# A change to a kernel

A Trainium2 kernel in raw Bass. Each change is traced through the code before it is run; then its result is given, and at the end why.

## The inputs

From the reference program:

~~~python
D_MODEL = 1024
BATCH = 1
SEQ = 512
DEPTH = 2
N_A_LAYERS = DEPTH // 2
N_B_LAYERS = DEPTH - N_A_LAYERS
HEAD_DIM = 64
SB_HEADS = D_MODEL // HEAD_DIM
NSA_HEADS = D_MODEL // HEAD_DIM
NSA_KV_GROUPS = 4
NSA_HPG = NSA_HEADS // NSA_KV_GROUPS
CMP_LEN = 32
CMP_STRIDE = 16
CMP_HIDDEN = 256
SEL_LEN = 64
SEL_TOPK = 16
WINDOW = 512
D_FF = 4 * D_MODEL
ROPE_THETA = 500000.0
ROT_DIM = HEAD_DIM // 4
Q_BLOCK = 128
NORM_EPS = 1e-5
NEG = -1e30
FORCED_SCORE = 1e6
DEPTH_2 = 1
MIX_WIDTH = D_MODEL
SWA_Q_HEADS = 8
SWA_KV_HEADS = 2
SWA_GROUP = SWA_Q_HEADS // SWA_KV_HEADS
WINDOW_2 = 128
BLOCK = 128
DIFF_HEADS = 4
DIFF_VDIM = 2 * HEAD_DIM
SWA_Q_COLS = SWA_Q_HEADS * HEAD_DIM
SWA_KV_COLS = SWA_KV_HEADS * HEAD_DIM
DIFF_QK_COLS = DIFF_HEADS * 2 * HEAD_DIM
DIFF_V_COLS = DIFF_HEADS * DIFF_VDIM
IN_COLS = SWA_Q_COLS + 2 * SWA_KV_COLS + 2 * DIFF_QK_COLS + DIFF_V_COLS
SWA_OUT = SWA_Q_HEADS * HEAD_DIM
DIFF_OUT = DIFF_HEADS * DIFF_VDIM
MEM_LEN = 256
CROSS_HEADS = 4
def setup_inputs(seed=0):
    out = dict(first_inputs(seed))
    for name, value in second_inputs(seed + 1).items():
        if name != "x":
            out[name + "_2"] = value
    return out
def setup_inputs(seed=0):
    import zlib
    import numpy as np
    out = dict(_drawn_inputs(seed))
    spreads = {}
    factors = {'kv_norm': 8.0,
     'nsa_gate_b': 4.53,
     'g_mix_2': 4.641,
     'sinks_2': 8.0,
     'lambda_q1_2': 6.379,
     'lambda_k1_2': 4.569,
     'lambda_k2_2': 4.039,
     'g_diff_2': 5.433,
     'g_cross_2': 8.0,
     'g_mem_2': 8.0,
     'g_mlp_2': 10.011,
     'g_final_2': 8.33}
    for name, (base, spread) in spreads.items():
        noise = np.random.default_rng([zlib.crc32(name.encode()), seed]).standard_normal(out[name].shape)
        drawn = base * np.exp(spread * noise) if base else spread * noise
        out[name] = __import__('jax').numpy.asarray(drawn.astype(out[name].dtype))
    for name, factor in factors.items():
        out[name] = (out[name] * factor).astype(out[name].dtype)
    return out
~~~

## The kernel

This version passes the check below. Parts that the changes do not touch are left out, as marked.

~~~python
import concourse.bass as bass
from concourse import mybir
from concourse.alu_op_type import AluOpType as ALU
from contextlib import ExitStack
import numpy as np
F32 = mybir.dt.float32
F32R = mybir.dt.float32r
I32 = mybir.dt.int32
ACT = mybir.ActivationFunctionType
AXL = mybir.AxisListType
P = 128
S = 512
# ... lines 13 to 16 left out
HD = 64
# ... lines 18 to 20 left out
NCP = 32
EPS = 1e-5
NEG = -1e30
BIG = 3e38
TWO_PI = 6.283185307179586
TP1 = 6.28125
TP2 = float(np.float32(np.round((TWO_PI - TP1) * 2.0 ** 20) / 2.0 ** 20))
TP3 = float(np.float32(TWO_PI - TP1 - TP2))
PI_SAFE = 3.1415925
MAGIC = 12582912.0
LAM_INIT = 0.2
STAGES = [("sb_qkv", 12), ("sb_o", 4), ("mlp0", 32), ("kv", 15), ("nsa_o", 4),
          ("mlp1", 32), ("in", 9), ("out", 4), ("ckv", 8), ("cq", 4), ("co", 4), ("mlp2", 32)]
FIRST = {}
NBLK = 0
for _name, _n in STAGES:
    FIRST[_name] = NBLK
    NBLK += _n
KEYS = FIRST["kv"]
VALUES = (KEYS + 4, KEYS + 6)
SQUEEZE = ((KEYS + 5, KEYS + 7), (KEYS + 10, KEYS + 12))
GATE = KEYS + 8
QUERIES = (KEYS + 9, KEYS + 11, KEYS + 13, KEYS + 14)
GAINED = [KEYS, KEYS + 1, KEYS + 2, KEYS + 3, VALUES[0], VALUES[1], GATE, *QUERIES]
GAINS = ["mix0", "mlp0", "kv", "mix1", "mlp1", "final1", "mix2", "mem", "cross", "mlp2", "final2"]
LATE_PARTS = (((4, 6), (5, 6), (6, 6), (0, 7)), ((1, 7), (2, 7), (3, 7), (4, 7)), ((5, 7), (6, 7), (7, 6), (7, 7)))
def build_program(nc, dram, out):
    b = FIRST
    with ExitStack() as ctx:
        base = [(nc.sbuf_base + 63) // 64 * 64]
        def place(name, shape, dt=F32, at=None):
            size = 4 * int(np.prod(shape[1:]))
            size = (size + 31) // 32 * 32
            if at is None:
                at = base[0]
                base[0] += size
            return nc.alloc_sbuf_tensor_at(name, shape, dt, offset=at)
        def sem(name):
            return ctx.enter_context(nc.semaphore(name))
        KB = 1024
        x = place("x_res", [P, KT, S])
        HOFF = base[0]
        h_hi = place("h_hi", [P, KT, S], F32R)
        h_lo = place("h_lo", [P, KT, S], F32R)
        w_raw = place("w_raw", [P, 2, KT, BLK])
        w_hi = place("w_hi", [P, 2, KT, BLK], F32R)
        w_lo = place("w_lo", [P, 2, KT, BLK], F32R)
        OOFF = base[0]
        o_hi = place("o_hi", [P, KT, S], F32R)
        o_lo = place("o_lo", [P, KT, S], F32R)
        AOFF = base[0]
        base[0] += 48 * KB
        NOFF = base[0]
        nrm = place("nrm", [P, 2, S])
        rstd = place("rstd", [P, S])
# ... lines 76 to 82 stand in the diff
        stick_mask = place("stick_mask", [P, 2, 2, 5 * P], at=XOFF)
        m_causal = place("m_causal", [P, S])
        m_swa = place("m_swa", [P, 2 * P])
        m_cmp = place("m_cmp", [P, QT, NCP])
        ident = place("ident", [P, P])
        ones = place("ones", [P, P])
        cosT = place("cosT", [P, S])
        sinT = place("sinT", [P, S])
        gain = place("gain", [P, len(GAINS), KT])
        gate_b = place("gate_b", [P, 48])
        sinks = place("sinks", [P, 8])
        nsink = place("nsink", [P, 8])
        cpos = place("cpos", [P, 2, 16])
        w2c = place("w2c", [P, 2, 2, HD])
        anyv = place("anyv", [P, 4])
        invf = place("invf", [P, 1])
        gdiff = place("gdiff", [P, 1])
        neglam = place("neglam", [P, 1])
        x_max, x_bias, x_sum, x_rcp = (place("x_" + n, [P, 4, QT]) for n in ("max", "bias", "sum", "rcp"))
        n_min, n_sum, n_rcp = (place("n_" + n, [P, 4, 2, 2]) for n in ("min", "sum", "rcp"))
        eps_c = place("eps_c", [P, 2])
        rcol = place("rcol", [P, QT])
        gain12 = place("gain12", [P, KT])
        hid_buf = place("hid_buf", [P, 2, S], at=NOFF)
        lamw = place("lamw", [P, 4, HD], at=AOFF + 32 * KB)
        lams = place("lams", [P, 8], at=AOFF + 34 * KB)
        lamp = place("lamp", [P, HD], at=AOFF + 35 * KB)
        assert base[0] <= nc.sbuf_usable_end, (base[0], nc.sbuf_usable_end)
        sb_qk = place("sb_qk", [P, 16, S], at=AOFF)
        v_sb = place("v_sb", [P, QT, 2 * S], at=AOFF + 32 * KB)
        step_raw = place("step_raw", [P, KT, S], at=OOFF + 16 * KB)
        left = place("left", [P, 3, 2, 5 * P], at=HOFF)
        leftT = place("leftT", [P, 2, 2, 5 * P], at=HOFF + 15 * KB)
        scaled_rows = place("scaled_rows", [P, 2, S], at=NOFF)
        tok_raw = place("tok_raw", [P, 4, 4, BLK], at=AOFF)
        tok_lo = place("tok_lo", [P, 4, 4, BLK], F32R, at=AOFF)
        tok_hi = place("tok_hi", [P, 4, 4, BLK], F32R, at=AOFF + 16 * KB)
        sum_raw = place("sum_raw", [P, 4, 4, P], at=AOFF + 32 * KB)
        sum_lo = place("sum_lo", [P, 4, 4, P], F32R, at=AOFF + 32 * KB)
        sum_hi = place("sum_hi", [P, 4, 4, P], F32R, at=AOFF + 40 * KB)
        warm = place("warm", [P, S], F32R, at=AOFF)
        first_product = place("first_product", [P, BLK], at=XOFF)
        sq2 = place("sq2", [P, S], at=XOFF + 2 * KB)
        e_cmp = place("e_cmp", [P, 2, 4, S], at=AOFF)
        kv_nat = place("kv_nat", [P, 8, S], at=AOFF + 16 * KB)
        b_raw = place("b_raw", [P, 16, 4, NCMP], at=AOFF + 40 * KB)
        k_slc = place("k_slc", [P, 4, S], at=AOFF + 32 * KB)
        k_win = place("k_win", [P, 4, S], at=AOFF + 40 * KB)
        q_plain = place("q_plain", [P, KT, S], at=AOFF)
        q_rot = place("q_rot", [P, KT, S], at=AOFF + 16 * KB)
        n_probs = place("n_probs", [P, 4, 2, 5 * P], at=HOFF)
        n_early = place("n_early", [P, 2, 2, 5 * P], at=OOFF + 6 * KB + 1024)
        n_probsT = place("n_probsT", [P, 2, 2, 5 * P], at=HOFF + 20 * KB)
# ... lines 136 to 141 stand in the diff
        turned_near = place("turned_near", [P, 2, S], at=NOFF)
        turned_far = place("turned_far", [P, 6, S], at=OOFF + 20 * KB)
        turned_keys = place("turned_keys", [P, 4, S], at=AOFF + 8 * KB)
        angle = place("angle", [P, 2, S], at=OOFF + 26 * KB)
        rope_i = place("rope_i", [P, S], I32, at=OOFF + 30 * KB)
        swapped = place("swapped", [P, 8, S], at=OOFF)
        inp = place("inp", [P, 13, S], at=AOFF)
        va = place("va", [P, QT, P], at=AOFF + 26 * KB)
        vd = place("vd", [P, QT, 512], at=AOFF + 28 * KB)
        ka_dup = place("ka_dup", [P, 2, S], at=AOFF + 36 * KB)
        od = place("od", [P, 4, S], at=AOFF + 40 * KB)
        va_T = place("va_T", [P, S], at=AOFF + 40 * KB)
        f_early = place("f_early", [P, 2, 2, 5 * P], at=OOFF + 16 * KB)
        f_probs = place("f_probs", [P, 4, 2, 5 * P], at=HOFF)
        f_probsT = place("f_probsT", [P, 2, 2, S], at=HOFF + 20 * KB)
        d_sq = place("d_sq", [P, S], at=XOFF)
        f_min, f_nm, f_sink, f_sum, f_rcp = (place("f_" + n, [P, 4, 2, 2], at=XOFF + (4 + i) * KB)
                                             for i, n in enumerate(("min", "nm", "sink", "sum", "rcp")))
        d_sum = place("d_sum", [P, 4, QT], at=XOFF + 9 * KB)
        q_hi = place("q_hi", [P, KT, S], F32R, at=AOFF)
        mk_hi = place("mk_hi", [P, KT, MEM], F32R, at=AOFF + 16 * KB)
        q_raw = place("q_raw", [P, KT, S], at=OOFF)
        q_lo = place("q_lo", [P, KT, S], F32R, at=OOFF)
        mk_raw = place("mk_raw", [P, 4, 4, MEM], at=OOFF + 16 * KB)
        mk_lo = place("mk_lo", [P, 4, 4, MEM], F32R, at=OOFF + 16 * KB)
        c_v = place("c_v", [P, 2, D], at=AOFF + 24 * KB)
        mem = place("mem_in", [P, KT, MEM], at=AOFF + 32 * KB)
        m_lo = place("m_lo", [P, KT, MEM], F32R, at=AOFF + 4 * KB)
        m_hi = place("m_hi", [P, KT, MEM], F32R, at=AOFF + 40 * KB)
        x_probs = place("x_probs", [P, 2, QT, MEM], at=AOFF + 32 * KB)
        x_probsT = place("x_probsT", [P, 2, 2, S], at=AOFF + 40 * KB)
        x_turned_hi = place("x_turned_hi", [P, 2, 2, S], F32R, at=AOFF + 40 * KB)
        x_turned_lo = place("x_turned_lo", [P, 2, 2, S], F32R, at=XOFF)
        macc = place("macc", [P, MEM], at=AOFF)
        msq = place("msq", [P, MEM], at=AOFF + 2 * KB)
        mrstd = place("mrstd", [P, MEM], at=AOFF + KB)
        ps = ctx.enter_context(nc.psum_tensor("ps", [P, 8, S], F32))
        flat = ps[:, :, :].rearrange("p a b -> p (a b)")
        raw_landed = [sem("raw_landed0"), sem("raw_landed1")]
        hi_ready, split_ready = sem("hi_ready"), sem("split_ready")
        tile_done, tile_free = sem("tile_done"), sem("tile_free")
        x_landed = [sem("x_landed%d" % i) for i in range(4)]
        w_landed = [sem("w_landed%d" % i) for i in range(3)]
        wf_hi, wf_lo, sums_landed = sem("wf_hi"), sem("wf_lo"), sem("sums_landed")
        first_landed, const_landed, mem_landed, pos_landed = sem("first_landed"), sem("const_landed"), sem("mem_landed"), sem("pos_landed")
        out_stored, shifted, dup_k, dup_a = sem("out_stored"), sem("shifted"), sem("dup_k"), sem("dup_a")
        sq_ready, acc_ready, sum_done = sem("sq_ready"), sem("acc_ready"), sem("sum_done")
        std_ready, rstd_ready = sem("std_ready"), sem("rstd_ready")
        mem_hi, mem_split, mem_squared, mem_added, final1_ready = (sem(n) for n in (
            "mem_hi", "mem_split", "mem_squared", "mem_added", "final1_ready"))
        rstd_copied, xg_ready, xp_ready = (sem(n) for n in ("rstd_copied", "xg_ready", "xp_ready"))
        hhi_ready, h_ready, xn_ready = sem("hhi_ready"), sem("h_ready"), sem("xn_ready")
        hid_y, hid_hi, hid_ready, hid_scaled = sem("hid_y"), sem("hid_hi"), sem("hid_ready"), sem("hid_scaled")
        tok_made, tok_gained, tok_high, tok_ready = sem("tok_made"), sem("tok_gained"), sem("tok_high"), sem("tok_ready")
        sums_made, sums_high, plain_high, plain_ready = sem("sums_made"), sem("sums_high"), sem("plain_high"), sem("plain_ready")
        product_done, product_copied, product_added = sem("product_done"), sem("product_copied"), sem("product_added")
        warm_ready = sem("warm_ready")
        late_done, late_free = sem("late_done"), sem("late_free")
        k_mask, k_s, k_left, k_scan, k_scaled, k_step, k_shi, k_slo, k_t, k_c, k_pv, k_hi, k_lo = (sem("k_" + n) for n in (
            "mask", "s", "left", "scan", "scaled", "step", "shi", "slo", "t", "c", "pv", "hi", "lo"))
        inputs_high, inputs_low = sem("inputs_high"), sem("inputs_low")
        c_s, c_mx, c_nm, c_p, c_rc, c_pn, c_t, c_c0, c_c1, c_pv, c_ohi, c_olo = (sem("x_" + n) for n in (
            "s", "mx", "nm", "p", "rc", "pn", "t", "c0", "c1", "pv", "ohi", "olo"))
        n_s, n_mx, n_nm, n_p, n_rc, n_pn, n_pv, n_ohi, n_olo = (sem("n_" + n) for n in (
            "s", "mx", "nm", "p", "rc", "pn", "pv", "ohi", "olo"))
# ... lines 207 to 213 stand in the diff
        trig_v, trig_a = sem("trig_v"), sem("trig_a")
        r_swapped, r_sines, r_cosines, r_turned = sem("r_swapped"), sem("r_sines"), sem("r_cosines"), sem("r_turned")
        f_s, f_mx, f_low, f_bias, f_snk, f_p, f_den, f_rc, f_scaled, f_a, f_t, f_c0, f_c1, f_pv, f_hi, f_lo = (sem("f_" + n) for n in (
            "s", "mx", "low", "bias", "snk", "p", "den", "rc", "scaled", "a", "t", "c0", "c1", "pv", "hi", "lo"))
        va_turned, va_ready = sem("va_turned"), sem("va_ready")
        d_od, d_squared, d_summed, d_log, d_rstd, d_scaled, d_turned, d_hi, d_lo = (sem("d_" + n) for n in (
            "od", "squared", "summed", "log", "rstd", "scaled", "turned", "hi", "lo"))
        def wait(eng, s, value):
            if not isinstance(value, int) or value > 0:
                eng.wait_ge(s, value)
        def f32(ap):
            return ap.bitcast(F32)
        def span(start, n):
            return bass.ds(start, n) if not isinstance(start, int) else slice(start, start + n)
        def norm(first, splits, squares, parts):
            return dict(first=first, splits=splits, squares=squares, parts=parts)
        sq, acc, acc2 = nrm[:, 0, :], nrm[:, 1, :], rstd[:, :]
        g_of = lambda name: gain[:, GAINS.index(name), :]
        x_split = lambda g: (x, S, g, h_hi, h_lo)
        NORMS = dict(
            mix0=norm(None, [x_split(g_of("mix0"))], [(x, S, None, acc)], "T"),
            mlp0=norm(b["sb_o"], [x_split(g_of("mlp0"))], [(x, S, None, acc)], "T"),
            kv=norm(b["kv"] - 4, [x_split(None)], [(x, S, None, acc)], "TN"),
            mlp1=norm(b["nsa_o"], [x_split(g_of("mlp1"))], [(x, S, None, acc)], "T"),
            mix2=norm(b["in"] - 4, [x_split(gain12)], [(x, S, None, acc), (x, S, g_of("final1"), acc2)], "double"),
            mem=norm(None, [], [], "memory"),
            cross=norm(b["out"], [x_split(g_of("cross"))], [(x, S, None, acc)], "T"),
            mlp2=norm(b["co"], [x_split(g_of("mlp2"))], [(x, S, None, acc)], "T"),
            final2=norm(NBLK - 4, [], [(x, S, None, acc)], "columns"))
        counts = [0, 0, 0]
        for i, k in enumerate(NORMS.values()):
            k.update(i=i, h0=counts[0], s0=counts[1], a0=counts[2])
            counts[0] += KT * len(k["splits"])
            counts[1] += KT * len(k["squares"])
            counts[2] += max(0, KT - 1) * len(k["squares"]) + (k["parts"] == "double") - (k["parts"] == "columns")
            k["a1"] = counts[2]
        def square_of(name, t, p):
            if name == "mix0":
                return rstd[:, :] if t % 2 == 0 else sq
            return sq2[:, :] if p else sq
        def square_free(k, name, t, p):
            if name == "mix0":
                return k["a0"] + t - 2
            return k["a0"] + len(k["squares"]) * (t - 2) + p + 1 if t > 1 else 0
        def scalar_tile(act, name, t, squares=True, splits=True, final=None):
            k = NORMS[name]
            if name == "mix0":
                act.wait_ge(x_landed[t // 2], 16)
            elif final is not None:
                act.wait_ge(*final)
            else:
                act.wait_ge(tile_free, 4 + 2 * k["first"] + t + 1)
            for src, n, g, hi, lo in k["splits"] if splits else []:
                act.activation(hi[:, t, 0:n], src[:, t, :], ACT.Copy, scale=1.0 if g is None else g[:, t:t + 1]).then_inc(hhi_ready, 1)
            m = len(k["squares"])
# ... lines 269 to 370 left out
        def tensor_idle(pe, rows, n):
            for _ in range(n):
                pe.matmul(ps[:, IDLE_BANK, :], rows[:, 0:P], rows, start=True, stop=True)
# ... lines 374 to 416 left out
        def gained_parts(blk):
# ... lines 418 to 421 left out
            return [(BLK * k, HD if blk == GATE else BLK, g[:, k:k + 1]) for k in range(KT)]
# ... lines 423 to 465 left out
        def part_of_first(c):
            return slice(2 * c, 2 * c + 2)
# ... lines 468 to 487 left out
        def tensor_first(pe):
            pe.wait_ge(tile_free, 2)
            for k in range(KT):
# ... lines 491 to 493 left out
                for j in (0, 1):
                    w = slice(j * P, j * P + P)
# ... lines 496 to 498 left out
        def tensor_block_T(pe, blk, par, r_hi, r_lo, n, ready=None, tiles=(0, 1), root=None, order=tuple(range(KT)), last=None, inner=None,
# ... lines 500 to 505 left out
            for j in tiles:
# ... lines 507 to 509 left out
                for k in order:
# ... lines 511 to 520 left out
                    w = slice(j * P, j * P + P)
# ... lines 522 to 527 left out
            for j in tiles if late else ():
                for k in behind:
                    if j == 0:
                        wait(pe, *(ready(k) if callable(ready) else (ready[0], ready[1] + ready[2] * k + 1)))
                    w = slice(j * P, j * P + P)
# ... lines 533 to 943 left out
        def tensor_sb(pe):
            def scores(k):
                p = k // 2
                for i in (0, 1):
# ... lines 948 to 950 left out
                    for e in (0, 1):
                        r = slice(HD * e, HD * e + HD)
# ... lines 953 to 964 left out
            def values(k):
# ... lines 966 to 969 left out
                for n, (j, t) in enumerate(BLOCKS[k % 2]):
                    for e in (0, 1):
                        mm = pe.matmul(ps[HD * e:HD * e + HD, 7, P * t:P * t + P], v_sb[:, j, P * p + HD * e:P * p + HD * e + HD],
# ... lines 973 to 991 left out
        def scalar_sb(act):
            def beta(k):
                wait(act, k_t, k - 2)
                for i in (0, 1):
# ... lines 996 to 998 left out
                    act.activation(left_of(k)[:, :, at:at + w], ps[:, bank:bank + 2, 0:w], ACT.Sigmoid,
                                   scale=-HD ** -0.5).then_inc(k_left, 1)
# ... lines 1001 to 1043 left out
        def pool_sb(pool):
# ... lines 1045 to 1053 left out
            for t in range(KT):
                rows, step = scaled_rows[:, t % 2, :], step_raw[:, t, :]
                pool.tensor_tensor(rows, x[:, t, :], rstd[:, :], ALU.mult).then_inc(k_scaled, 1)
                pool.wait_ge(k_scaled, t + 1)
                pool.tensor_scalar(step[:, 0:1], rows[:, 0:1], -1.0, None, ALU.mult)
                pool.tensor_tensor(step[:, 1:S], rows[:, 0:S - 1], rows[:, 1:S], ALU.subtract).then_inc(k_step, 1)
# ... lines 1060 to 1069 left out
        def tensor_cross(pe):
            def scores(h):
                wait(pe, c_p, h)
                pe.wait_ge(inputs_low, inputs_done(h, "q"))
                for t in range(QT):
                    for kc in range(2):
                        rows = slice(P * t, P * t + P)
                        mm = three(pe, ps[:, SCORE_BANK + t // 2, MEM * (t % 2):MEM * (t % 2) + MEM],
                                   q_hi[:, 2 * h + kc, rows], q_lo[:, 2 * h + kc, rows], mk_hi[:, 2 * h + kc, :], mk_lo[:, h, kc, :],
# ... lines 1079 to 1088 left out
            def values(h):
# ... lines 1090 to 1097 left out
                for mt in range(2):
                    for j in range(2):
                        if h < SPLIT_VALUES:
                            cols = slice(P * mt, P * mt + P)
# ... lines 1102 to 1262 left out
        def diff_rows(c):
            return slice(HD * c, HD * c + HD)
        def tensor_mixed(pe):
# ... lines 1266 to 1304 left out
            def values(n):
# ... lines 1306 to 1314 left out
                else:
# ... lines 1316 to 1321 left out
                    for m, (j, t) in enumerate(blocks(n)):
                        for e in (0, 1):
                            mm = pe.matmul(ps[HD * e:HD * e + HD, 6 + p % 2, P * t:P * t + P],
                                           va[:, j, HD * (p // 2):HD * (p // 2) + HD], turned[:, S * e + P * m:S * e + P * m + P],
# ... lines 1326 to 1420 left out
        def vector_mixed(dve):
            def largest(n):
                wait(dve, f_t, n - 3)
                for i in (0, 1):
# ... lines 1425 to 1428 left out
                    for e in (0, 1):
                        ins = dve.tensor_tensor_reduce(weights_of(n)[:, e, at:at + w], ps[:, bank(n, i, e), off:off + w], mask, -HD ** -0.5, BIG,
# ... lines 1431 to 1511 left out
                    each(m)
                    if m == NF + 2:
                        between(dve)
            def each(m):
                if 4 <= m < NF:
                    largest(m)
                if 4 <= m < NF + 2:
                    combine(m - 2)
                if 4 <= m < NF + 1:
                    inverse(m - 1)
                if m in (8, 10, 11):
                    sums((8, 10, 11).index(m))
                if m in (13, 14):
                    scale_diff(m - 13)
                if 3 <= m < NF + 3:
                    copy(m - 3)
                if 4 <= m < NF + 4:
                    output(m - 4)
                if NF - 2 <= m < NF:
                    low_diff(m - NF + 2)
            return first, second, rest
        def pool_mixed(pool):
            for n in range(NF):
                pool.wait_ge(f_rc, n + 1)
                if n >= ND:
                    for i in (0, 1):
                        t, at, k0, w = part(n, i)
                        both = weights_of(n)[:, :, at:at + w]
                        ins = pool.tensor_tensor(both, both, f_rcp[:, n % 4, :, i].unsqueeze(2).broadcast_to([P, 2, w]), ALU.mult)
                    ins.then_inc(f_scaled, 1)
                else:
                    for i in (0, 1):
                        t, at, k0, w = part(n, i)
                        ins = pool.tensor_scalar(weights_of(n)[:, 1, at:at + w], weights_of(n)[:, 1, at:at + w],
                                                 f_rcp[:, n % 4, 1, i:i + 1], neglam[:, 0:1], ALU.mult, ALU.mult)
                    ins.then_inc(f_scaled, 1)
                if n in (5, 7, 9):
                    h = (n - 5) // 2
                    pool.wait_ge(d_od, h + 1)
                    wait(pool, d_summed, h)
                    pool.tensor_tensor(d_sq[:, :], od[:, h, :], od[:, h, :], ALU.mult).then_inc(d_squared, 1)
        cs_max, cs_sum, cs_gate = (sem("cs_" + n) for n in ("max", "sum", "gate"))
        GROUPS = 4
        NSA = []
        for g in range(GROUPS):
            units = [(g, 2 * g + i, half, br) for i in (0, 1) for half in (0, 1) for br in (0, 1)]
            units.insert(2 if g == 0 else 0, (g, None, 0, 0))
            NSA += units
        NU = len(NSA)
        CMP_AT = [NSA.index((g, None, 0, 0)) for g in range(GROUPS)]
        TURN_AT = {4 + 3 * i: 6 + i for i in range(6)}
        EARLY_N = 2
        LAST_OF = {p: max(n for n in range(NU) if NSA[n][1] == p) for p in range(2 * GROUPS)}
        n_keys = (k_slc, k_win)
        def probs_of(n):
# ... lines 1567 to 1572 stand in the diff
            def scores(n):
                g, p, half, br = NSA[n]
                if p is None:
                    wait(pe, n_mx, 2 * n)
                    if g == 0:
                        pe.wait_ge(ccmp_done, 3)
                    for t in range(QT):
                        for i in (0, 1):
                            at = 4 * NCP * t + 2 * NCP * i
                            mm = pe.matmul(ps[:, 0, at:at + 2 * NCP], q_plain[:, 2 * g + i, P * t:P * t + P],
                                           k_cmp[:, g, :, :].rearrange("p a b -> p (a b)"), start=True, stop=True)
                    mm.then_inc(n_s, 2)
                    return
                if half + br == 0:
                    pe.wait_ge(t_turned, 5 + p)
                for i in (0, 1):
                    t, at, w = segment(half, i)
                    wait(pe, n_mx, 2 * (n - 1) + i + 1)
                    for e in (0, 1):
                        r = slice(HD * e, HD * e + HD)
                        mm = pe.matmul(ps[:, score_at(n, i, e), 0:w], q_rot[r, p, P * t:P * t + P], n_keys[br][r, g, 0:w],
                                       start=True, stop=True)
                    mm.then_inc(n_s, 1)
            def turn(n):
                g, p, half, br = NSA[n]
                pe.wait_ge(n_pn, n + 1)
                if n == 0:
                    pe.wait_ge(n_mx, 2 * EARLY_N)
                wait(pe, n_c0, n)
                wait(pe, n_c1, n_heads(n))
                if p is None:
                    for t in range(QT):
                        mm = pe.transpose(ps[:, 4, P * t:P * t + P], pcmp[:, P * t:P * t + P], ident[:, :])
                else:
                    for e in (0, 1):
                        for m, (j, t) in enumerate(BLOCKS[half]):
                            at = segment(half, TILES[half].index(t))[1] + P * j
                            c = 4 * S + P * (5 * e + m)
                            mm = pe.transpose(flat[:, c:c + P], probs_of(n)[:, e, at:at + P], ident[:, :])
                mm.then_inc(n_t, 1)
            def values(n):
                g, p, half, br = NSA[n]
                if p is None:
                    return
                rows = lambda e: slice(HD * e, HD * e + HD)
                if half + br == 0:
                    wait(pe, n_olo, p)
                pe.wait_ge(n_c0, n + 1)
                pe.wait_ge(n_c1, n_heads(n) + 1)
# ... lines 1622 to 1630 stand in the diff
                                       n_probsT[:, n % 2, e, P * m:P * m + P], start=(half + br == 0 and m == 0),
                                       stop=(half == 1 and br == 1 and m == 4))
                mm.then_inc(n_pv, 1)
            def first_scores(pe):
                pe.wait_ge(dup_k, 256)
                pe.wait_ge(g_ready, 1)
                pe.wait_ge(cgel, 5)
                scores(0)
            def rest():
                turn(0)
                scores(2)
                values(0)
                scores(3)
                for m in range(4, NU):
                    scores(m)
                    if m >= 5:
                        values(m - 4)
                    turn(m - 3)
                values(NU - 4)
                turn(NU - 3)
                pe.wait_ge(n_mx, 2 * NU)
            def second():
                values(NU - 3)
                turn(NU - 2)
            def third():
                values(NU - 2)
                turn(NU - 1)
            return first_scores, lambda: scores(1), rest, {1: second, 4: third, 7: lambda: values(NU - 1)}
        def scalar_nsa(act):
            def expo(n):
                g, p, half, br = NSA[n]
                if p is None:
                    act.wait_ge(n_nm, g + 1)
                    act.activation(pcmp[:, :], pcmp[:, :], ACT.Exp, scale=HD ** -0.5).then_inc(n_p, 1)
                    return
                act.wait_ge(n_mx, 2 * n + 2)
                for i in (0, 1):
                    t, at, w = segment(half, i)
                    for e in (0, 1):
                        ins = act.activation(probs_of(n)[:, e, at:at + w], probs_of(n)[:, e, at:at + w], ACT.Exp, scale=-1.0,
                                             bias=n_min[:, n % 4, e, i:i + 1], accum_out=n_sum[:, n % 4, e, i:i + 1])
                ins.then_inc(n_p, 1)
            def copy(n):
                g, p, half, br = NSA[n]
                act.wait_ge(n_t, n + 1)
                if p is None:
                    wait(act, n_pv, n_heads(CMP_AT[g - 1]) if g > 1 else 0)
                    act.wait_ge(t_turned, 6)
                    act.activation(cmpT[:, g % 2, :], ps[:, 4, :], ACT.Copy).then_inc(n_c0, 1)
                    return
                wait(act, n_pv, n_heads(n) - 1)
                act.activation(n_probsT[:, n % 2, :, :].rearrange("p a b -> p (a b)")[:, 0:S], ps[:, 4, :], ACT.Copy).then_inc(n_c0, 1)
            def high(n):
                p = NSA[n][1]
                if p is not None and LAST_OF[p] == n:
# ... lines 1686 to 1698 left out
        rows_of = lambda ap: ap.rearrange("p (a b) -> p a b", b=NCP)
        cmp4 = lambda ap: ap.rearrange("p (a b) -> p a b", a=QT)
        over_rows = lambda k: cstat[:, k, :].unsqueeze(2).broadcast_to([P, 16, NCP])
        def vector_nsa(dve):
            def largest(n):
                g, p, half, br = NSA[n]
                if p is None:
# ... lines 1706 to 1708 left out
                    dve.tensor_tensor(heads(pcmp[:, :]), heads(ps[:, 0, :]), m_cmp[:, :, :].unsqueeze(2).broadcast_to([P, QT, 4, NCP]),
# ... lines 1710 to 1716 left out
                for i in (0, 1):
                    t, at, w = segment(half, i)
                    dve.wait_ge(n_s, 2 * n + i + 1)
                    for e in (0, 1):
                        ins = dve.tensor_tensor_reduce(probs_of(n)[:, e, at:at + w], ps[:, score_at(n, i, e), 0:w], m_causal[:, S - w:S],
                                                       -HD ** -0.5, BIG, ALU.add, ALU.min, n_min[:, n % 4, e, i:i + 1])
# ... lines 1723 to 1847 left out
        def tensor_compress(pe, c, half):
# ... lines 1849 to 1852 left out
            for k in range(KT):
                r = slice((16 * c + 8 * half + k) * TC, (16 * c + 8 * half + k + 1) * TC)
# ... lines 1855 to 1857 left out
        def tensor_turn_hidden(pe):
# ... lines 1859 to 1861 left out
            mm.then_inc(cturned, 1)
        def tensor_compressed(pe):
            pe.wait_ge(cgel, 5)
            pe.wait_ge(tile_free, 4 + 2 * QUERIES[2] + 2)
            for rows in (slice(0, HD), slice(HD, P)):
                for m in range(2):
                    pe.matmul(ps[rows, 2, 0:TC], w2c[:, 0, m, :], cact[:, m, :], start=(m == 0), stop=(m == 1))
            for g in range(4):
                for m in range(2):
                    mm = pe.matmul(ps[:, 3, HD * g:HD * g + HD], cval[:, m, g, :, :].rearrange("p a b -> p (a b)"),
# ... lines 1872 to 1875 left out
        def pool_compress(pool):
            pool.wait_ge(tile_free, 4 + 2 * (b["kv"] + 2))
            pool.memset(k_cmp[:, :, :, :], 0.0).then_inc(half_ready, 1)
            pool.memset(e_cmp[:, :, :, S - 1:S], 0.0).then_inc(half_ready, 1)
            pool.wait_ge(half_ready, 2)
            for c in range(2):
                for g in range(4):
                    src = kv_nat[HD * (g % 2):HD * (g % 2) + HD, 2 * c + g // 2, :]
                    pool.dma_start(e_cmp[0:HD, c, g, :], src).then_inc(shifted, 16)
                    pool.dma_start(e_cmp[HD:P, c, g, 0:S - 1], src[:, 1:S]).then_inc(shifted, 16)
            pool.wait_ge(shifted, 256)
            for c in range(2):
                wait(pool, b_split, c)
                for g in range(4):
                    e = e_cmp[:, c, g, 0:16 * 32].rearrange("p (n j l) -> p j n l", j=8, l=2)
                    for half in range(2):
                        n = slice(half, half + NCMP)
                        pool.tensor_tensor(b_raw[:, 8 * half:8 * half + 8, g, :], e[:, :, n, 0],
                                           cpos[:, c, 8 * half:8 * half + 8].unsqueeze(2).broadcast_to([P, 8, NCMP]),
                                           ALU.add).then_inc(b_added, 1)
            pool.wait_ge(t_turned, 4)
            pool.wait_ge(b_split, 2)
            for dst, t0 in ((k_slc, 4), (k_win, 6)):
                for g in range(4):
                    for half in range(2):
                        pool.dma_start(dst[HD * half:HD * half + HD, g, :],
                                       kv_nat[HD * (g % 2):HD * (g % 2) + HD, t0 + g // 2, :]).then_inc(dup_k, 16)
        raw_rows = b_raw[:, :, :, :].rearrange("p a b c -> p (a b c)")
        def scalar_rows(c):
            def high(act):
                act.wait_ge(b_added, 8 * (c + 1))
                act.wait_ge(tile_done, 2 * KEYS)
                act.activation(bh[:, 16 * TC * c:16 * TC * (c + 1)], raw_rows, ACT.Copy).then_inc(b_hi, 1)
            return high
        def vector_rows(c):
            def low(dve):
                dve.wait_ge(b_hi, c + 1)
                dve.tensor_tensor(bl[:, 16 * TC * c:16 * TC * (c + 1)], raw_rows, f32(bh[:, 16 * TC * c:16 * TC * (c + 1)]),
                                  ALU.subtract).then_inc(b_split, 1)
            return low
        def vector_squeezed(dve, c):
            dve.wait_ge(tile_done, 2 * SQUEEZE[c][1] + 2)
            dve.tensor_copy(cpre[0:TC, BLK * c:BLK * c + BLK], ps[0:TC, SQUEEZE_BANK[c], 0:BLK]).then_inc(tile_free, 2)
        hu, hw, he = cpre[0:TC, :], cwork[0:TC, :], cexpb[0:TC, :]
        def vector_gelu_argument(dve):
            dve.wait_ge(tile_free, 4 + 2 * SQUEEZE[1][1] + 2)
            dve.tensor_tensor(hw, hu, hu, ALU.mult).then_inc(cgel, 1)
            dve.wait_ge(cgel, 1)
            dve.tensor_scalar(hw, hw, 0.044715, 1.0, ALU.mult, ALU.add).then_inc(cgel, 1)
            dve.wait_ge(cgel, 2)
            dve.tensor_tensor(he, hw, hu, ALU.mult).then_inc(cgel, 1)
        def scalar_gelu(act):
            act.wait_ge(cgel, 3)
            act.activation(he, he, ACT.Sigmoid, scale=2.0 * 0.7978845608028654).then_inc(cexp, 1)
            act.preload_act_table_set("exp_and_others")
        def vector_gelu(dve):
            dve.wait_ge(cexp, 1)
# ... lines 1933 to 1938 stand in the diff
                four = ps[:, 6, TC * (2 + m):TC * (3 + m)].rearrange("p (g n) -> p g n", g=4).unsqueeze(2).broadcast_to([P, 4, 4, NCMP])
                ins = dve.tensor_copy(cval[:, m, :, :, 0:NCMP], four)
            ins.then_inc(cgel, 1)
        def vector_compressed(dve):
            dve.wait_ge(ccmp, 1)
# ... lines 1944 to 1950 stand in the diff
                done[0] += 1
                ins.then_inc(trig_v, 1)
                dve.wait_ge(trig_v, done[0])
            ang, n = angle[:, 0, :], angle[:, 1, :]
            if table == 0:
                dve.wait_ge(pos_landed, 16)
                link(dve.tensor_copy(n, rope_i[:, :]))
                link(dve.tensor_scalar(ang, n, invf[:, 0:1], None, ALU.mult))
            for shift, add, dst in [((0.0, 0.0, sinT), (0.25, TWO_PI / 4, cosT))[table]]:
                link(dve.tensor_scalar(n, ang, 1.0 / TWO_PI, shift, ALU.mult, ALU.add))
                link(dve.tensor_scalar(n, n, MAGIC, None, ALU.add))
                link(dve.tensor_scalar(n, n, -MAGIC, None, ALU.add))
                link(dve.scalar_tensor_tensor(out=dst[:, :], in0=n, scalar=-TP1, in1=ang, op0=ALU.mult, op1=ALU.add))
                link(dve.scalar_tensor_tensor(out=dst[:, :], in0=n, scalar=-TP2, in1=dst[:, :], op0=ALU.mult, op1=ALU.add))
                link(dve.scalar_tensor_tensor(out=dst[:, :], in0=n, scalar=-TP3, in1=dst[:, :], op0=ALU.mult, op1=ALU.add))
                link(dve.tensor_scalar(dst[:, :], dst[:, :], add, PI_SAFE, ALU.add, ALU.min))
                link(dve.tensor_scalar(dst[:, :], dst[:, :], -PI_SAFE, None, ALU.max))
        def scalar_trig(act, table):
            act.wait_ge(trig_v, 10 + 8 * table)
            t = (sinT, cosT)[table]
            act.activation(t[:, :], t[:, :], ACT.Sin).then_inc(trig_a, 1)
        FIRST_CONSTS = [("eps", eps_c), ("ones", ones)]
        CONSTS = [("m_stick", m_stick), ("m_causal", m_causal), ("m_swa", m_swa), ("m_cmp", m_cmp), ("ident", ident),
                  ("cos1", cosT), ("sin1", sinT),
                  ("gate_b", gate_b), ("sinks", sinks), ("cpos", cpos), ("w2c", w2c), ("anyv", anyv), ("invf", invf),
                  ("gdiff", gdiff), ("lamw", lamw)]
        def full(t):
            return t[tuple(slice(None) for _ in t.shape)]
        def vector_consts(dve):
            dve.wait_ge(const_landed, 16 * len(CONSTS))
            for k in range(2):
                dve.tensor_tensor_reduce(lamp[:, :], lamw[:, 2 * k, :], lamw[:, 2 * k + 1, :], 1.0, 0.0, ALU.mult, ALU.add,
                                         lams[:, k:k + 1]).then_inc(lam_s, 1)
                dve.wait_ge(lam_s, k + 1)
            dve.wait_ge(lam_e, 1)
            dve.tensor_tensor(lams[:, 4:5], lams[:, 3:4], lams[:, 2:3], ALU.subtract).then_inc(lam_s, 1)
            dve.wait_ge(lam_s, 3)
            dve.tensor_scalar(neglam[:, :], lams[:, 4:5], -LAM_INIT, None, ALU.add).then_inc(lam_s, 1)
            dve.tensor_scalar(nsink[:, :], sinks[:, :], -1.0, None, ALU.mult).then_inc(lam_s, 1)
            dve.tensor_scalar(gdiff[:, :], gdiff[:, :], 1.0 - LAM_INIT, None, ALU.mult).then_inc(lam_s, 1)
            dve.tensor_tensor(gain12[:, :], g_of("final1"), g_of("mix2"), ALU.mult).then_inc(lam_s, 1)
            dve.wait_ge(lam_s, 7)
            dve.engine_nop().then_inc(consts_ready, 1)
        def scalar_consts(act):
            act.wait_ge(lam_s, 2)
            act.activation(lams[:, 2:4], lams[:, 0:2], ACT.Exp).then_inc(lam_e, 1)
        GATE_BANK = 4
        def tensor_gate_block(pe):
            par = GATE % 2
            pe.wait_ge(part_ready, GAINED.index(GATE) + 1)
            pe.wait_ge(tile_free, 2 * GATE + 1)
            for k in range(KT):
                if k == KT // 2:
                    pe.wait_ge(split_ready, GATE + 1)
                mm = three(pe, ps[0:HD, 2 * par, :], w_hi[:, par, k, 0:HD], w_lo[:, par, k, 0:HD], h_hi[:, k, :], h_lo[:, k, :],
                           k == 0, k == KT - 1)
            mm.then_inc(tile_done, 2)
        def tensor_gates(pe):
            pe.wait_ge(tile_free, 4 + 2 * GATE + 2)
            for t in range(QT):
                mm = pe.transpose(ps[:, GATE_BANK, P * t:P * t + HD], gates_T[:, P * t:P * t + P], ident[0:HD, 0:HD])
# ... lines 2012 to 2048 left out
        def _(pool):
# ... lines 2050 to 2058 left out
            for k in range(2):
                for half in range(2):
                    pool.dma_start(ka_dup[HD * half:HD * half + HD, k, :], inp[HD * k:HD * k + HD, 12, :]).then_inc(dup_a, 16)
# ... lines 2062 to 2202 left out
        def _(dve):
# ... lines 2204 to 2255 left out
            dve.tensor_tensor(gates_T[:, :], ps[0:HD, 2 * (GATE % 2), :], rstd[0:HD, :], ALU.mult).then_inc(tile_free, 2)
# ... lines 2257 to 2345 left out
HEAD_ORDER = np.concatenate([np.arange(0, 8), np.arange(16, 40), np.arange(8, 16), np.arange(40, HD)])
def head_order(w):
    return w.reshape(w.shape[0], -1, HD)[:, :, HEAD_ORDER].reshape(w.shape)
def constants():
# ... lines 2350 to 2359 left out
    n = np.arange(NCP)[None, None, :]
# ... lines 2361 to 2370 left out
    inv2 = (f(10000.0) ** (-np.arange(0, HD, 2, dtype=f) / f(HD))).astype(f)
# ... lines 2372 to 2377 left out
def layout(i):
# ... lines 2379 to 2397 left out
    rows = lambda a: np.ascontiguousarray(np.broadcast_to(a, (P,) + a.shape))
    lam = np.stack([i["lambda_q1_2"][0], i["lambda_k1_2"][0], i["lambda_q2_2"][0], i["lambda_k2_2"][0]])
    w2c = i["cmp_w2"].reshape(2, 2, P, HD).transpose(2, 0, 1, 3).copy()
    w2c[:, 0] = w2c[:, 0][:, :, HEAD_ORDER]
    d = dict(
        wstream=np.stack(blocks), xT=features(i["x"][0]), memT=features(i["mem_2"][0]),
        gains=np.ascontiguousarray(np.stack(gains).reshape(len(GAINS), KT, P).transpose(2, 0, 1)),
        gate_b=rows(i["nsa_gate_b"][0]), sinks=rows(i["sinks_2"][0]), lamw=rows(lam),
        cpos=np.ascontiguousarray(i["cmp_pos"].reshape(2, 16, P).transpose(2, 0, 1)),
        w2c=np.ascontiguousarray(w2c),
        gdiff=np.ascontiguousarray(i["g_diff_2"][0][:, None]), positions=rows(i["positions_2"][0]))
# ... lines 2409 to 2421 left out
~~~

## The check

Each version is built for the chip and then run in the instruction-level simulator with its race detector on. The run must end, and the outputs must be finite and agree with the reference within bounds. A version can fail by a data race, a semaphore race, a deadlock, NaN or inf, wrong values, a read of memory that it has not written, or a refusal by the build. The simulator fills memory that was never written with NaN and refuses most reads of bytes that still belong to an earlier tile.

## Change 1, to the kernel above

~~~diff
--- before.py
+++ after.py
@@ -76,7 +76,7 @@
         XOFF = base[0]
         v_kv = place("v_kv", [P, QT, S])
         k_cmp = place("k_cmp", [P, 4, 2, NCP])
-        v_cmp = place("v_cmp", [P, 4, HD])
+        v_cmp = place("v_cmp", [P, 3, 4, HD])
         gates = place("gates", [P, QT, 48])
         pcmp = place("pcmp", [P, S])
         m_stick = place("m_stick", [P, P], at=XOFF + 10 * KB)
@@ -136,6 +136,7 @@
         cmpT = place("cmpT", [P, 2, S], at=NOFF + KB)
         cstat = place("cstat", [P, 4, 16], at=NOFF)
         cpre, cwork, cexpb = (place("c" + n, [P, 2 * BLK], at=OOFF + 2 * i * KB) for i, n in enumerate(("pre", "work", "expb")))
+        v_first = place("v_first", [P, 4, HD], at=OOFF + 4 * KB)
         cact = place("cact", [P, 2, 4 * NCMP], at=OOFF + 6 * KB)
         cval = place("cval", [P, 2, 4, 4, NCP], at=OOFF + 16 * KB)
         gates_T = place("gates_T", [HD, S], at=OOFF + 20 * KB)
@@ -207,7 +208,7 @@
         n_t, n_c0, n_c1 = sem("n_t"), sem("n_c0"), sem("n_c1")
         b_added, b_hi, b_split, half_ready, cgel, cexp, ccmp, ccmp_done = (sem("c_" + n) for n in (
             "add", "bhi", "bsplit", "half", "gel", "exp", "cmp", "done"))
-        cturned = sem("c_turned")
+        cturned, v_cleared = sem("c_turned"), sem("v_cleared")
         part_high, part_ready, gates_turned = sem("part_high"), sem("part_ready"), sem("gates_turned")
         t_swapped, t_sines, t_cosines, t_turned = sem("t_swapped"), sem("t_sines"), sem("t_cosines"), sem("t_turned")
         gsum, g_ready, lam_s, lam_e, consts_ready = sem("gsum"), sem("g_ready"), sem("lam_s"), sem("lam_e"), sem("consts_ready")
@@ -1567,6 +1568,8 @@
             return n_early[:, n, :, :] if n < EARLY_N else n_probs[:, n % 4, :, :]
         def score_at(n, i, e):
             return (4 if n < EARLY_N else 0) + 2 * i + e
+        def v_padded(g):
+            return v_cmp[:, g - 1, :, :] if g else v_first[:, :, :]
         def n_heads(n):
             return sum(NSA[m][1] is not None for m in range(n))
         def tensor_nsa(pe):
@@ -1622,9 +1625,7 @@
                 if half + br == 2:
                     pe.wait_ge(n_c0, CMP_AT[g] + 1)
                     for e in (0, 1):
-                        hh = 2 * (p % 2) + e
-                        r = slice(NCP * hh, NCP * hh + NCP)
-                        pe.matmul(ps[rows(e), 7, :], v_cmp[r, g, :], cmpT[r, g % 2, :], start=False, stop=False)
+                        pe.matmul(ps[rows(e), 7, :], v_padded(g)[:, 2 * (p % 2) + e, :], cmpT[:, g % 2, :], start=False, stop=False)
                 for m, (j, t) in enumerate(BLOCKS[half]):
                     for e in (0, 1):
                         mm = pe.matmul(ps[rows(e), 7, P * t:P * t + P], v_kv[:, j, BLK * br + HD * g:BLK * br + HD * g + HD],
@@ -1933,6 +1934,8 @@
             dve.tensor_tensor(hw, he, hu, ALU.mult).then_inc(cgel, 1)
         def vector_turned(dve):
             dve.memset(cval[:, :, :, :, NCMP:NCP], 0.0)
+            dve.memset(v_first[:, :, :], 0.0).then_inc(v_cleared, 1)
+            dve.memset(v_cmp[:, :, :, :], 0.0).then_inc(v_cleared, 1)
             dve.wait_ge(cturned, 1)
             dve.tensor_copy(cact[:, :, :], ps[:, 6, 0:2 * TC].rearrange("p (m n) -> p m n", m=2))
             for m in range(2):
@@ -1944,7 +1947,12 @@
             for e in (0, 1):
                 r = slice(HD * e, HD * e + HD)
                 dve.tensor_copy(k_cmp[r, :, e, 0:NCMP], ps[r, 2, 0:TC].rearrange("p (g n) -> p g n", g=4)).then_inc(ccmp_done, 1)
-            dve.tensor_copy(v_cmp[:, :, :], ps[:, 3, 0:4 * HD].rearrange("p (g n) -> p g n", g=4)).then_inc(ccmp_done, 1)
+            dve.wait_ge(v_cleared, 2)
+            for h in range(4):
+                r = slice(NCP * h, NCP * h + NCP)
+                dve.tensor_copy(v_first[r, h, :], ps[r, 3, 0:HD])
+                ins = dve.tensor_copy(v_cmp[r, :, h, :], ps[r, 3, HD:4 * HD].rearrange("p (g n) -> p g n", g=3))
+            ins.then_inc(ccmp_done, 1)
         def vector_trig(dve, table):
             done = [10 * table]
             def link(ins):
~~~

### Trace

1. The hunks in order.
- Hunk 1: `v_cmp` grows from [P,4,HD] to [P,3,4,HD], which moves `gates`, `pcmp` and all later base placements.
- Hunk 2: new `v_first` [P,4,HD] at OOFF + 4 KB.
- Hunk 3: new semaphore `v_cleared`.
- Hunk 4: new helper `v_padded(g)`.
- Hunk 5: the compressed-value matmul into bank 7 contracts over 128 rows instead of 32.
- Hunk 6: two more DVE memsets in `vector_turned`, each adding 1 to `v_cleared`.
- Hunk 7: one copy out of PSUM bank 3 becomes a wait and eight quadrant copies; the last adds 1 to `ccmp_done`.

2. Space. With KT=8, QT=4, BLK=256, as the shapes imply, the sum runs up to the assert. x, h, w, o, A, nrm and rstd take 16+32+48+32+48+4+2 = 182 KiB = 186368 bytes. From XOFF: 8192+1024+3072+768+2048 = 15104. Masks, tables and small tiles from `m_causal` to `gain12` add 11136. The total above the rounded base is 212608 bytes, against about 208 KiB usable (the Trainium skill's SBUF page). The growth is 2048 bytes. It fits.

3. Overlays at XOFF. `v_kv` is 0..8K, `k_cmp` 8..9K, `v_cmp` now 9..12K, `gates` 12..12.75K, `pcmp` 12.75..14.75K. Which fixed overlays hit 9..12K? `stick_mask` ends at 10K, `m_stick` is 10..10.5K, `d_sum` starts at 9K. The first two belong to the stick-breaking stage, which precedes sb_o, mlp0 and kv. `m_stick` already lay under `gates` before the change. `d_sum` belongs to the mixed stage, after the NSA reads. `sq2` is 2..4K and `first_product` starts at 0. The memset of `v_cmp` runs in `vector_turned`, after the squeezed blocks of kv have been multiplied, so the stick stage's readers are behind it. No fixed overlay reaches the moved `gates` or `pcmp`.

4. Overlay of `v_first`, OOFF+4K..5K. The triple `cpre, cwork, cexpb` stands at 0, 2K and 4K, 2 KB each, so `v_first` is the first half of `cexpb`, that is of `he`. Is `he` still needed when `dve.memset(v_first[:, :, :], 0.0)` runs? ScalarE writes `he` in the sigmoid that increments `cexp`, and `vector_gelu` waits for `cexp` 1. The last printed read is `dve.tensor_tensor(hw, he, hu, ALU.mult).then_inc(cgel, 1)` on DVE, whose result is `hw`. `vector_turned` comes later on DVE, since its own `cturned` wait depends on the transposed hidden rows. This is a write after a read on one engine, with `dve.memset(cval...)` between. The Trainium skill describes VectorE as strict FIFO, with the next op starting once the pipeline has emptied; its same-engine warning concerns read after write. The earlier read was issued first and its elements are consumed before that.

5. Could PE read `he` in `tensor_turn_hidden`? Its reading lines are left out. The printed final product goes to `hw` in `cwork` (2K..4K), which the memset does not touch, so nothing printed makes `he` an operand there.

6. How long must `v_first` live? Use is under `half + br == 2`, which only (half 1, br 1) meets, the last unit of a pair. For g=0 that is p=0 and p=1. Neighbours in the region: `cact` 6K..about 7K, `n_early` 7K..17K, `cval` 16..20K, `turned_far` from 20K. None touches 4..5K. `o_hi` tile p covers 2p..2p+2 KB, so p=0 is 0..2K, p=1 is 2..4K, and p=2 is 4..6K, the first overwrite. The body of `high` is left out, but it is gated on `LAST_OF[p] == n`, and its result for p=2 needs the last values of p=2. PE issues those after all of p=1, and the Trainium skill states that MATMULs complete in program order. `swapped` at OOFF is paired with the mixed stage's `r_swapped`, later. The placement holds.

7. Layout of the copies. Bank 3 is made with stationary `cval[:, m, g, :, :]`, 4 repeats × 32 = 128 output rows, columns HD*g. Row 32h+n therefore holds value n for every h.
- h=0: `v_first[0:32, 0, :]` takes columns 0..63; `v_cmp[0:32, :, 0, :]` takes 64..255 as [32,3,64].
- h=2: rows 64..95, slot 2.
- h=3: rows 96..127, slot 3.

Shapes agree on both sides, 192 elements per partition in the second copy. The starts 0/32/64/96 match between PSUM input and SBUF output, and each copy has one fp32 PSUM input on VectorE, which is legal.

8. Index in the matmul. `v_padded(0)` is `v_first`; `v_padded(3)` is `v_cmp[:, 2]`, inside the three slots. The head slot is `2 * (p % 2) + e`. Scores place head (i,e) at 64i+32e within each tile t, and p = 2g+i gives the same number. For p=5, e=1: g=2, slot 3, rows 96..127 nonzero. The other 96 stationary rows are zero, so the sum equals the old 32-row sum.

9. Can zero times something be NaN? `cmpT[:, g % 2, :]` is copied from `ps[:, 4, :]`, which four transposes fill over all 128 rows and 512 columns. `pcmp` is filled as four heads × 32 × four tiles, and the old code multiplied all four quadrants of it in turn. Keys at n=31 come from the Pool memset of `k_cmp`, and value row 31 from the zeroed `cval`. Every element read is written and finite.

10. Who writes the zeros before the copies? Both memsets cover the whole tiles. `dve.wait_ge(v_cleared, 2)` orders them before the quadrant writes; the two increments come from DVE alone, with no other user of the semaphore. They stand before the `cturned` wait and cannot block. The first quadrant copy starts only after both memsets have completed.

11. `ccmp_done` still reaches 3: two from `k_cmp`, one from the h=3 `v_cmp` copy. PE waits for 3 in the g=0 compressed scores, unit 2, before any value use. The seven unmarked copies precede the marked one on DVE, which is strict FIFO, and the h=3 `v_first` copy is also before it. The longer read of bank 3 ends before the same release count as before.

12. The matmul itself. Stationary [128,64], moving [128,512], output 64 partitions at 64e and one full bank of 512 fp32. It now has the same row position as the neighbouring `v_kv` matmuls, which use 128 rows, so different row tiles no longer alternate in bank 7. `start=False`: the first block of (0,0) cleared the bits, and the blocks of both halves covered all four tiles before (1,1), so it accumulates as before.

13. Slot reuse of `cmpT`. For g=2 ScalarE waits `n_pv` ≥ n_heads(CMP_AT[1]) = n_heads(9) = 8, which is all of group 0. Reading all 128 rows instead of 32 stays under the same count. For g=3 the count is n_heads(18) = 16, all of group 1.

14. Weighing. No fault was met in space, indices, counts or operands. The riskiest new access is the memset of `v_first` over `cexpb`; it closes by `dve.tensor_tensor(hw, he, hu, ALU.mult)` being the last printed reader, earlier on the same in-order engine, with ScalarE's write already behind `cexp`. The later overwrite by `o_hi` tile 2 comes only after p=2's last values. What remains open is left-out code touching OOFF+4K. The forecast is a pass.

Verdict before the run: it passes the check (chance of passing: 88 in 100).

### Result

The version failed with a data race.

~~~text
RaceCondition: Single-core race (core 0)
WRITE(v_first_127) without proper synchronization with prior op READ(cexpb_126) which is DVE instruction #530, but this WRITE is only synchronized with DVE instructions through #521.
Prior Instruction I-15560 : DVE TensorTensor wait:S[c_exp]>=1 out=[dt.float32@cwork_125_set:[[512, 124], [1, 512]]] in=[dt.float32@cexpb_126_set:[[512, 124], [1, 512]], dt.float32@cpre_124_set:[[512, 124], [1, 512]]] op=AluOpType.mult  update:S[c_gel]++1
Current Instruction I-15568 : DVE Memset out=[dt.float32@v_first_127_set:[[256, 128], [1, 256]]] mode=Const constant=0  update:S[v_cleared]++1
~~~

## Trying a fix

The message sets the write of `v_first`, DVE I-15568, against the read of `cexpb` by DVE instruction #530, I-15560, which adds 1 to `c_gel`. Both tiles start at OOFF + 4 KB; `v_first` takes 1 KB, the first half of `cexpb`. The write is synchronized with DVE only through #521, so issue order on one engine does not count as completion of the read. #530 is the product in `vector_gelu`; its increment is the fourth of `cgel`, after three in `vector_gelu_argument`. `vector_turned` then clears `v_first` with no wait on that count. The added memset, on bytes chosen by the new placement, sets the race off. A repair can put a wait for `cgel` at 4 before this memset. That covers the last printed reader and keeps the placement. The `v_cmp` memset does not touch these bytes.

~~~diff
--- before.py
+++ after.py
@@ -1935,4 +1935,5 @@
         def vector_turned(dve):
             dve.memset(cval[:, :, :, :, NCMP:NCP], 0.0)
+            dve.wait_ge(cgel, 4)
             dve.memset(v_first[:, :, :], 0.0).then_inc(v_cleared, 1)
             dve.memset(v_cmp[:, :, :, :], 0.0).then_inc(v_cleared, 1)
~~~

The wait reaches 4 only when the product that reads `cexpb` has completed, and that product stands earlier on DVE, so the wait cannot block. The fifth increment follows on the same engine after the wait, so the count stays sound. ScalarE's sigmoid write is already behind `cexp`. No space changes. The remaining risk is a second race hidden by the first, in left-out code touching `v_first` or the wider `v_cmp`; printed placements show none. Chance of passing: 88 in 100.

The patched version passed the check.

The run confirms that a wait for `cgel` at 4 closes the reported pair and hides no second fault in the simulator; the patched version was not run on a chip. This cures the fault, because the clearing now follows the product's completion. No part of the change is given up. The `v_cmp` memset, which shares no bytes with `cexpb`, also stands behind the wait, which it does not need. The wait is one repair and not the only one: placing `v_first` on bytes that `cexpb` does not use would also remove the reported pair.

## Why change 1 failed

The rule comes from the message: a later write to the same bytes, even when both instructions are on VectorE, needs a wait or an explicit drain that proves the end of the earlier read. The kernel's own chain shows the same habit, for example `dve.wait_ge(cgel, 1)` between dependent DVE ops. Before the change no printed line of `vector_turned` wrote to these bytes, so the product's read had no overwriter there and needed no such wait.

For a chip, the case is unclear. The Trainium skill calls the VectorE queue strict FIFO, yet says that an op that is not held starts before its predecessor's pipeline has emptied, and that the drain does not make a same-engine read-after-write safe. The pair here is a write after a read, and the `cval` memset stands between the two.

The trace in hindsight. Step 4 went wrong. It found the exact overlap and the exact pair, then closed with "The earlier read was issued first and its elements are consumed before that". That took FIFO issue, plus "the next op starting once the pipeline has emptied", for proof of order. The printed code gave the sign: `vector_gelu_argument` waits on `cgel` between its own DVE ops, whereas no printed wait for the last product's increment stands before the memset, and `dve.wait_ge(cturned, 1)` comes only after it.

Step 14 repeated the closure, naming this as the riskiest access and "the same in-order engine" as its guard. The space sum of step 2 (212608 bytes), the slots of step 8 and the counts of step 13 recount correctly. Step 11's FIFO use is a different matter: there another engine waits on the last copy's increment, and the patched version keeps that form and passes.

To carry over. When a new tile is placed over a retired scratch tile in raw Bass, find the wait that proves the end of the old tile's last reads and writes before the first write of the new tile, even when both are on VectorE; queue order alone is refused by the race detector.
